# A change to a kernel

A Trainium2 kernel in Tile. Each change is traced through the code before it is run; then its result is given, and at the end why.

## The inputs

From the reference program:

~~~python
D_MODEL = 1024
BATCH = 1
SEQ = 1024
DEPTH = 2
DEC_BATCH = 8
DEC_SEQ = 8
PAST_LEN = 2048
PAGE_SIZE = 128
HEAD_DIM = 64
N_HEADS = 8
N_KV_HEADS = 2
GQA_GROUP = N_HEADS // N_KV_HEADS
D_ATTN = N_HEADS * HEAD_DIM
D_KV = N_KV_HEADS * HEAD_DIM
WINDOW = 128
BLOCK = 128
D_CONV = D_MODEL // 2
CONV_WIDTH = 31
POOL_WINDOWS = (2, 4, 8, 16)
N_POOL_GROUPS = len(POOL_WINDOWS)
POOL_GROUP_DIM = D_MODEL // N_POOL_GROUPS
POOL_BUF = max(POOL_WINDOWS) - 1
D_FF = -(-(8 * D_MODEL) // (3 * 256)) * 256
N_EVEN = (DEPTH + 1) // 2
N_ODD = DEPTH // 2
D_IN_EVEN = 2 * D_CONV + D_ATTN + 2 * D_KV
RMS_EPS = 1e-6
LN_EPS = 1e-5
NEG_INF = -1e30
kernel_name = 'hybrid_conv_swa_pool_decoder_step'
_drawn_inputs = setup_inputs
def setup_inputs(seed: int = 0) -> dict:
    key = jax.random.key(seed)
    ks = jax.random.split(key, 24)
    f32 = jnp.float32
    def nrm(k, shape, scale):
        return jax.random.normal(k, shape, f32) * scale
    win_buf = min(WINDOW, PAST_LEN)
    return {
        'x_prompt': nrm(ks[0], (BATCH, SEQ, D_MODEL), 1.0),
        'x_sample': nrm(ks[1], (DEC_BATCH, DEC_SEQ, D_MODEL), 1.0),
        'cache_conv': nrm(ks[2], (N_EVEN, DEC_BATCH, CONV_WIDTH - 1, D_CONV), 0.5),
        'cache_k': nrm(ks[3], (N_EVEN, DEC_BATCH, win_buf, N_KV_HEADS, HEAD_DIM), 1.0),
        'cache_v': nrm(ks[4], (N_EVEN, DEC_BATCH, win_buf, N_KV_HEADS, HEAD_DIM), 1.0),
        'state_pool': nrm(ks[5], (N_ODD, DEC_BATCH, POOL_BUF, D_MODEL), 1.0),
        'norm_mix': 1.0 + nrm(ks[6], (DEPTH, D_MODEL), 0.02),
        'norm_ffn': 1.0 + nrm(ks[7], (DEPTH, D_MODEL), 0.02),
        'w_in': nrm(ks[8], (N_EVEN, D_MODEL, D_IN_EVEN), D_MODEL ** -0.5),
        'q_norm': 1.0 + nrm(ks[9], (N_EVEN, HEAD_DIM), 0.02),
        'k_norm': 1.0 + nrm(ks[10], (N_EVEN, HEAD_DIM), 0.02),
        'sinks': nrm(ks[11], (N_EVEN, N_HEADS), 0.5),
        'w_dw': nrm(ks[12], (N_EVEN, CONV_WIDTH, D_CONV), CONV_WIDTH ** -0.5),
        'b_dw': nrm(ks[13], (N_EVEN, D_CONV), 0.02),
        'conv_norm_g': 1.0 + nrm(ks[14], (N_EVEN, D_CONV), 0.02),
        'conv_norm_b': nrm(ks[15], (N_EVEN, D_CONV), 0.02),
        'w_out': nrm(ks[16], (N_EVEN, D_CONV + D_ATTN, D_MODEL), (D_CONV + D_ATTN) ** -0.5),
        'w_pool': nrm(ks[17], (N_ODD, N_POOL_GROUPS, POOL_GROUP_DIM, POOL_GROUP_DIM), POOL_GROUP_DIM ** -0.5),
        'pool_scale': 1.0 + nrm(ks[18], (N_ODD, D_MODEL), 0.02),
        'w_gate': nrm(ks[19], (DEPTH, D_MODEL, D_FF), D_MODEL ** -0.5),
        'w_up': nrm(ks[20], (DEPTH, D_MODEL, D_FF), D_MODEL ** -0.5),
        'w_down': nrm(ks[21], (DEPTH, D_FF, D_MODEL), D_FF ** -0.5),
    }
def setup_inputs(seed=0):
    import zlib
    import numpy as np
    out = dict(_drawn_inputs(seed))
    spreads = {}
    factors = {'norm_ffn': 3.126,
     'q_norm': 25.55,
     'sinks': 165.458,
     'b_dw': 3.269,
     'conv_norm_g': 5.577,
     'conv_norm_b': 6.514,
     'pool_scale': 73.244}
    for name, (base, spread) in spreads.items():
        noise = np.random.default_rng([zlib.crc32(name.encode()), seed]).standard_normal(out[name].shape)
        drawn = base * np.exp(spread * noise) if base else spread * noise
        out[name] = __import__('jax').numpy.asarray(drawn.astype(out[name].dtype))
    for name, factor in factors.items():
        out[name] = (out[name] * factor).astype(out[name].dtype)
    return out
~~~

## The kernel

This version passes the check below.

~~~python
from collections import deque
from contextlib import ExitStack
import numpy as np
import concourse.bass as bass
import concourse.tile as tile
from concourse import mybir
from concourse.masks import make_identity
F32 = mybir.dt.float32
F32R = mybir.dt.float32r
BF16 = mybir.dt.bfloat16
AF = mybir.ActivationFunctionType
ALU = mybir.AluOpType
PSUM = bass.MemoryType.PSUM
P = 128
D = 1024
KT = D // P
SEQ = 1024
DEC = 8
NS = DEC * DEC
FF = 2816
FT = FF // P
CW = 31
HALO = CW - 1
CT = 4
HD = 64
NH = 8
WIN = 128
PB = 15
RMS_EPS = 1e-6
LN_EPS = 1e-5
NEG = -1e30
C0 = (0, 384, 768)
CWID = (384, 384, 320)
NC = 3
PC = (384, 384, 256)
HALF = (slice(0, 64), slice(64, 128))
IN_FIRST = ['a0', 'g0', 'k', 'a1', 'g1', 'v', 'q0', 'q1', 'q2', 'q3']
IN_FILL = ['a2', 'g2', 'a3', 'g3']
NB = 2
APART = (0, 3)
HEAD = (0, 2)
TAIL = (2, 0)
PRE = (False, True, True)
SS_PE = (False, True, True)
LATE = (False, False, False)
SQ_EARLY = (True, False, False)
EXTS_LATE = False
NT = 6
LAG = 4000.0
NORM_DVE = 0
CONV_LOW = 3000
POOL_LOW = 300
PRM = {}
def _prm_layout():
    at = 0
    for name, n in (('norm_mix', 2 * KT), ('norm_ffn', 2 * KT), ('pool_scale', KT), ('w_dw', CT * CW), ('b_dw', CT),
                    ('cn_g', CT), ('cn_b', CT), ('qg', 1), ('kg', 1), ('sinks', NH), ('sink_rows', 1), ('rcnt', 4 * 16)):
        PRM[name] = at
        at += n
    return at
NPRM = _prm_layout()
def _plan(layer):
    def mid(f):
        return [(n, layer, j) for j in range(f, f + NB) for n in ('gate', 'up')] + [('down', layer, j) for j in range(f, f + NB)]
    def apart(f, n):
        u, before = [], []
        for i in list(range(n)) * NC:
            g = f + i * NB
            gu = [(m, layer, j) for j in range(g, g + NB) for m in ('gate', 'up')]
            u += gu[:2] + before + gu[2:]
            before = [('down', layer, j) for j in range(g, g + NB)]
        return u + before
    h, t = HEAD[layer], TAIL[layer]
    u = apart(0, h) if h else []
    last = FT - t * NB
    for f in range(h * NB, last, NB):
        u += mid(f)
    if t:
        u += apart(last, t)
    return u
def _units():
    u = [('in', n) for n in IN_FIRST + IN_FILL]
    u += [('out', k) for k in range(KT)]
    return u + _plan(0) + [('pool', 0), ('pool', 1)] + _plan(1)
UNITS = _units()
def r32(ap):
    return ap.bitcast(F32)
class Paced:
    def __init__(self, engine, rate, fixed):
        self.engine, self.rate, self.fixed, self.t = engine, rate, fixed, 0.0
    def __getattr__(self, name):
        f = getattr(self.engine, name)
        def call(*a, **k):
            if name in ('matmul', 'transpose'):
                src = k.get('rhs', k.get('in_'))
                n = 1
                for d in (src.shape[1:] if name == 'matmul' else [P]):
                    n *= d
                self.t += n / 2.4 * (1 if src.dtype == F32R else 4) + 3
            else:
                n = 1
                for d in (k['out'] if 'out' in k else a[0]).shape[1:]:
                    n *= d
                self.t += n * self.rate + self.fixed
            return f(*a, **k)
        return call
class Weights:
    def __init__(self, nc, w_ap, raw_pool):
        self.nc, self.w, self.raw = nc, w_ap, raw_pool
        self.slots, self.kept = deque(), []
        self.loaded, self.next, self.ahead = deque(), 0, 1
    def add_pool(self, pool, n, name):
        self.slots.extend((pool, f"{name}{i}") for i in range(n))
    def load(self, convert=True):
        nc = self.nc
        if self.next >= len(UNITS):
            return
        slot = self.slots.popleft()
        pool, nm = slot
        raw = self.raw.tile([P, 1024], F32, tag="raw", name="raw")
        hi = pool.tile([P, 1024], F32R, tag=nm + "h", name="whi")
        lo = pool.tile([P, 1024], F32R, tag=nm + "l", name="wlo")
        nc.sync.dma_start(out=raw, in_=self.w[self.next])
        unit = UNITS[self.next]
        scale = 0.5 if unit[0] == 'in' and unit[1][0] == 'a' else 1.0
        if unit[0] != 'pool':
            self.slots.append(slot)
        else:
            self.kept.append(slot)
        self.loaded.append((hi, lo))
        self.next += 1
        def conv():
            self.S.activation(hi, raw, AF.Copy, scale=scale)
            if scale == 1.0:
                self.V.tensor_tensor(lo, raw, r32(hi), ALU.subtract)
            else:
                self.V.scalar_tensor_tensor(lo, raw, scale, r32(hi), ALU.mult, ALU.subtract)
        if not convert:
            return conv
        conv()
    def release(self):
        self.slots.extend(self.kept)
        self.kept = []
    def take(self, n):
        while len(self.loaded) < n + self.ahead and self.next < len(UNITS):
            self.load()
        return [self.loaded.popleft() for _ in range(n)]
class Act:
    def __init__(self, pool, c):
        w = CWID[c]
        self.hi, self.lo = [None, None], [None, None]
        for h in range(2):
            self.hi[h] = pool.tile([P, 4, w], F32R, tag=f"xh{c}{h}", name=f"xh{c}{h}")
            self.lo[h] = pool.tile([P, 4, w], F32R, tag=f"xl{c}{h}", name=f"xl{c}{h}")
    def __call__(self, kt):
        return self.hi[kt // 4][:, kt % 4, :], self.lo[kt // 4][:, kt % 4, :]
def body(tc, I, O):
    with ExitStack() as ctx:
        ctx.enter_context(tc.manual_schedule(engines={mybir.EngineType.PE}))
        _body(ctx, tc, I, O)
def _body(ctx, tc, I, O):
    nc = tc.nc
    V, S, T, G = Paced(nc.vector, 1.04, 65), Paced(nc.scalar, 0.85, 190), Paced(nc.tensor, 0, 0), nc.gpsimd
    cp = ctx.enter_context(tc.tile_pool(name="const", bufs=1))
    xp = ctx.enter_context(tc.tile_pool(name="xp", bufs=1))
    tp = ctx.enter_context(tc.tile_pool(name="tp", bufs=1))
    wraw = ctx.enter_context(tc.tile_pool(name="wraw", bufs=2))
    wa = ctx.enter_context(tc.tile_pool(name="wa", bufs=1))
    ps = ctx.enter_context(tc.tile_pool(name="ps", bufs=7, space=PSUM))
    st = ctx.enter_context(tc.tile_pool(name="st", bufs=1, space=PSUM))
    W = Weights(nc, I['w'], wraw)
    W.V, W.S = V, S
    W.add_pool(wa, 3, "wa")
    prm = cp.tile([P, NPRM], F32, name="prm")
    def pcol(name, i=0, n=1):
        return prm[:, PRM[name] + i:PRM[name] + i + n]
    def tmp():
        return tp.tile([P, 384], F32, tag="t", bufs=NT, name="t")
    def small(n):
        return tp.tile([P, 8], F32, tag="sm", bufs=8, name="sm")[:, :n]
    def bank():
        return ps.tile([P, 512], F32, tag="ps", name="ps")
    def sbank():
        return st.tile([P, 512], F32, tag="st", name="st")
    later, bg = [], deque()
    def flush():
        todo, later[:] = list(later), []
        for f in todo:
            f()
        pump()
    def pump(slack=0.0):
        while bg and V.t < T.t + slack:
            bg.popleft()()
        V.t = max(V.t, T.t - LAG)
    def low(n):
        return tc.high_priority(offset=-n)
    def mm3(out, pairs):
        n = len(pairs)
        for i, ((wh, wl), (xh, xl)) in enumerate(pairs):
            T.matmul(out=out, lhsT=wh, rhs=xh, start=i == 0, stop=False)
            T.matmul(out=out, lhsT=wh, rhs=xl, start=False, stop=False)
            T.matmul(out=out, lhsT=wl, rhs=xh, start=False, stop=i == n - 1)
        flush()
    def wcol(u, k):
        cs = slice(k * P, (k + 1) * P)
        return u[0][:, cs], u[1][:, cs]
    def split(dst, src):
        S.activation(dst[0], src, AF.Copy)
        V.tensor_tensor(dst[1], src, r32(dst[0]), ALU.subtract)
    def split_scaled(dst, src, g):
        S.activation(dst[0], src, AF.Identity, scale=g)
        V.scalar_tensor_tensor(dst[1], src, g, r32(dst[0]), ALU.mult, ALU.subtract)
    def rsqrt_of(r, p, w, e, then=None):
        r0 = tp.tile([P, 384], F32, tag="r0", bufs=1, name="r0")[:, :w]
        ev = (RMS_EPS, LN_EPS)[e]
        S.activation(r0, p, AF.Abs_reciprocal_sqrt, scale=-2.0, bias=eps[:, e:e + 1])
        S.activation(r, r0, AF.Square)
        def newton():
            V.scalar_tensor_tensor(r, p, -0.5 * ev, r, ALU.add, ALU.mult)
            V.scalar_tensor_tensor(r, r, 1.5, r0, ALU.add, ALU.mult)
            if then is not None:
                then()
        later.append(newton)
    class Norm:
        def __init__(self, c):
            self.c, self.w, self.n = c, CWID[c], 0
        def feed(self, src):
            if self.n == 0:
                self.sum = tp.tile([P, 384], F32, tag="ss", bufs=1, name="ss")[:, :self.w]
                S.activation(self.sum, src, AF.Square)
            else:
                q = tmp()[:, :self.w]
                S.activation(q, src, AF.Square)
                V.tensor_tensor(self.sum, self.sum, q, ALU.add)
            self.n += 1
        def on_pe(self, src):
            b = bank()[:, :self.w]
            for kt in range(KT):
                q = tmp()[:, :self.w]
                S.activation(q, src[:, kt, :], AF.Square)
                T.matmul(out=b, lhsT=ones_d, rhs=q, start=kt == 0, stop=kt == KT - 1)
            self.rs = tp.tile([P, 384], F32, tag=f"rs{self.c}", bufs=1, name="rs")[:, :self.w]
            rsqrt_of(self.rs, b, self.w, 0)
        def finish(self, then=None):
            self.rs = tp.tile([P, 384], F32, tag=f"rs{self.c}", bufs=1, name="rs")[:, :self.w]
            b = sbank()[:, :self.w]
            T.matmul(out=b, lhsT=ones_d, rhs=self.sum, start=True, stop=True)
            rsqrt_of(self.rs, b, self.w, 0, then)
    conv = tc.tile_pool(name="conv", bufs=1, side="right")
    cvp = conv.__enter__()
    acc = [cvp.tile([P, SEQ + NS], F32, tag=f"acc{i}", name=f"acc{i}") for i in range(CT)]
    convx = tc.tile_pool(name="convx", bufs=2, side="right")
    cxp = convx.__enter__()
    X = [Act(xp, c) for c in range(NC)]
    norms = [None] * NC
    Y = [None] * NC
    kv_pool = tc.tile_pool(name="kv", bufs=1)
    kvp = kv_pool.__enter__()
    kz = kvp.tile([P, 2, SEQ + NS], F32, name="kz")
    v_tok = kvp.tile([P, 9, P], F32, name="v_tok")
    x0_pool = tc.tile_pool(name="x0", bufs=1)
    x0p = x0_pool.__enter__()
    ones_d = cp.tile([P, P], F32, name="ones_d")
    V.memset(ones_d, -0.5 / D)
    eps = cp.tile([P, 2], F32, name="eps")
    V.memset(eps[:, 0:1], RMS_EPS)
    V.memset(eps[:, 1:2], LN_EPS)
    ones_h = cp.tile([P, P], F32, name="ones_h")
    V.memset(ones_h, 0.0)
    V.memset(ones_h[0:HD, 0:HD], -0.5 / HD)
    V.memset(ones_h[HD:P, HD:P], -0.5 / HD)
    ident = cp.tile([P, P], F32, name="ident")
    make_identity(nc, ident)
    ones_v = cp.tile([P, P], F32, name="ones_v")
    V.memset(ones_v, -0.5 / 512)
    x0, w0 = [], []
    for c in range(NC):
        x0.append(x0p.tile([P, KT, CWID[c]], F32, tag=f"x0{c}", name=f"x0{c}"))
        for k in range(0, KT, 2):
            nc.sync.dma_start(out=x0[c][:, k:k + 2, :], in_=I[f'x{c}'][:, k:k + 2, :])
            if c == 0 and k == 0:
                G.dma_start(out=prm, in_=I['prm'])
            if c == 0 and k in (0, 4, 6):
                w0.append(W.load(False))
    G.memset(kz[HD:P, 0, :], 0.0)
    G.memset(kz[0:HD, 1, :], 0.0)
    for kt in range(KT):
        if kt in (1, 4):
            w0.pop(0)()
        split_scaled(X[0](kt), x0[0][:, kt, :], pcol('norm_mix', kt))
    def squares(c):
        norms[c] = Norm(c)
        if not SS_PE[c]:
            for kt in range(KT):
                norms[c].feed(x0[c][:, kt, :])
    def measure(c):
        def scale():
            for kt in range(KT):
                V.tensor_tensor(x0[c][:, kt, :], x0[c][:, kt, :], norms[c].rs, ALU.mult)
                split_scaled(X[c](kt), x0[c][:, kt, :], pcol('norm_mix', kt))
        if SS_PE[c]:
            norms[c].on_pe(x0[c])
        else:
            norms[c].finish()
        if PRE[c]:
            later.append(scale)
    def scaled(b, c):
        if PRE[c]:
            return b
        t = tmp()[:, :CWID[c]]
        V.tensor_tensor(t, b, norms[c].rs, ALU.mult)
        return t
    V.tensor_scalar(pcol('qg'), pcol('qg'), HD ** -0.5, None, ALU.mult)
    def conv_taps(ct, e, es, t0, t1, then=None):
        s = acc[ct][:, SEQ:].rearrange("p (b t) -> p b t", b=DEC)
        left[ct] += CW
        def tap(k):
            left[ct] -= 1
            wk = pcol('w_dw', ct * CW + k)
            todo = [(acc[ct][:, t0:t1], e[:, t0 + k:t1 + k])]
            if t1 == SEQ:
                todo.append((s, es[:, :, k:k + DEC]))
            for dst, src in todo:
                if k == 0:
                    V.tensor_scalar(dst, src, wk, pcol('b_dw', ct), ALU.mult, ALU.add)
                else:
                    V.scalar_tensor_tensor(dst, src, wk, dst, ALU.mult, ALU.add)
        for k in range(CW):
            bg.append(lambda k=k: tap(k))
        if then is not None:
            bg.append(then)
    ln_done = [False] * NC
    left = [0] * CT
    def take_y(c):
        if Y[c] is None:
            Y[c] = Act(xp, c)
    def ln_start(c):
        w = CWID[c]
        cs = slice(C0[c], C0[c] + w)
        mb = bank()[:, :w]
        for ct in range(CT):
            T.matmul(out=mb, lhsT=ones_v, rhs=acc[ct][:, cs], start=ct == 0, stop=ct == CT - 1)
        def center():
            sqs = []
            for ct in range(CT):
                V.scalar_tensor_tensor(acc[ct][:, cs], mb, 2.0, acc[ct][:, cs], ALU.mult, ALU.add)
                sq = tmp()[:, :w]
                S.activation(sq, acc[ct][:, cs], AF.Square)
                sqs.append(sq)
            later.append(lambda: var(sqs))
        def var(sqs):
            vb = bank()[:, :w]
            for ct in range(CT):
                T.matmul(out=vb, lhsT=ones_v, rhs=sqs[ct], start=ct == 0, stop=ct == CT - 1)
            r = tp.tile([P, 384], F32, tag="r", bufs=1, name="r")[:, :w]
            rsqrt_of(r, vb, w, 1, lambda: out(r))
        def out(r):
            ts = []
            take_y(c)
            for ct in range(CT):
                t = tmp()[:, :w]
                V.tensor_tensor(t, acc[ct][:, cs], r, ALU.mult)
                S.activation(t, t, AF.Silu, scale=pcol('cn_g', ct), bias=pcol('cn_b', ct))
                ts.append(t)
            for ct in range(CT):
                split(Y[c](4 + ct), ts[ct])
            ln_done[c] = True
        later.append(center)
    def project(u, c):
        b = bank()[:, :CWID[c]]
        mm3(b, [(wcol(u, k), X[c](k)) for k in range(KT)])
        return b
    class Glu:
        def __init__(self, ct):
            self.ct = ct
            while ct > 1 and left[ct - 2]:
                if bg:
                    bg.popleft()()
                else:
                    flush()
            self.e = cxp.tile([P, HALO + SEQ], F32, tag="ext", bufs=2, name="ext")
            self.es = cxp.tile([P, DEC, HALO + DEC], F32, tag="exts", bufs=2, name="exts")
            V.memset(self.e[:, 0:HALO], 0.0)
            G.dma_start(out=self.es[:, :, 0:HALO], in_=I['cconv'][:, ct])
            self.u = W.take(2)
        def a(self, c):
            self.b = project(self.u[0], c)
        def g(self, c):
            b, bg_ = self.b, project(self.u[1], c)
            if self.ct == 0 and c == 0:
                measure(0)
            later.append(lambda: self.out(c, b, bg_))
        def out(self, c, b, bg_):
            e, es, w = self.e, self.es, CWID[c]
            th = tmp()[:, :w]
            S.activation(th, scaled(bg_, c), AF.Tanh, scale=0.5)
            ar = scaled(b, c)
            pump(1300.0)
            V.scalar_tensor_tensor(e[:, HALO + C0[c]:HALO + C0[c] + PC[c]], th[:, :PC[c]], 1.0, ar[:, :PC[c]], ALU.add, ALU.mult)
            if c == 2:
                V.scalar_tensor_tensor(es[:, :, HALO:], th[:, 256:320].rearrange("p (b t) -> p b t", b=DEC), 1.0,
                                       ar[:, 256:320].rearrange("p (b t) -> p b t", b=DEC), ALU.add, ALU.mult)
            if self.ct in APART:
                conv_taps(self.ct, e, es, C0[c], C0[c] + PC[c],
                          (lambda: later.append(lambda: ln_start(c))) if self.ct == 3 else None)
            elif c == 2:
                conv_taps(self.ct, e, es, 0, SEQ)
            if c == 2:
                G.dma_start(out=O['conv_p'][:, self.ct], in_=e[:, SEQ:])
                G.dma_start(out=O['conv_s'][:, self.ct], in_=es[:, :, DEC:])
    def head_norm(b, c, dsts, g):
        w = CWID[c]
        us, sq = scaled(b, c), tmp()[:, :w]
        S.activation(sq, us, AF.Square)
        def fin():
            m = sbank()[:, :w]
            T.matmul(out=m, lhsT=ones_h, rhs=sq, start=True, stop=True)
            r = tp.tile([P, 384], F32, tag="r", bufs=1, name="r")[:, :w]
            def out():
                for rows, dst in dsts:
                    V.scalar_tensor_tensor(dst, us[rows], g[rows], r[rows], ALU.mult, ALU.mult)
            rsqrt_of(r, m, w, 0, out)
        later.append(fin)
    def values(b, c):
        w = CWID[c]
        if PRE[c]:
            vt = tmp()[:, :w]
            S.activation(vt, b, AF.Copy)
        else:
            vt = scaled(b, c)
        if c == 2:
            G.dma_start(out=O['v_p'], in_=vt[:, 128:256])
            G.dma_start(out=O['v_s'], in_=vt[:, 256:320])
        def fin():
            tb = bank()
            nf = PC[c] // P
            for j in range(nf):
                T.transpose(out=tb[:, j * P:(j + 1) * P], in_=vt[:, j * P:(j + 1) * P], identity=ident)
            S.activation(v_tok[:, 3 * c:3 * c + nf, :], tb[:, :nf * P].rearrange("p (j d) -> p j d", d=P), AF.Copy)
            if c == 2:
                tb = bank()
                T.transpose(out=tb[0:NS, 0:P], in_=vt[:, 256:320], identity=ident)
                S.activation(v_tok[0:NS, 8, :], tb[0:NS, 0:P], AF.Copy)
        later.append(fin)
    def heads(name, u, c):
        b = project(u, c)
        w, o = CWID[c], C0[c]
        if name == 'k':
            head_norm(b, c, [(HALF[kv], kz[HALF[kv], kv, o:o + w]) for kv in range(2)], pcol('kg'))
        elif name == 'v':
            values(b, c)
        else:
            head_norm(b, c, [(slice(0, P), q_sb[:, int(name[1]), o:o + w])], pcol('qg'))
    gl = Glu(0)
    u, = W.take(1)
    for c in range(NC):
        gl.a(c)
        if c == 0:
            squares(0)
        if c + 1 < NC and SQ_EARLY[c + 1]:
            squares(c + 1)
        gl.g(c)
        if c + 1 < NC and not SQ_EARLY[c + 1]:
            squares(c + 1)
        if c + 1 < NC and not LATE[c + 1]:
            measure(c + 1)
        if c == 0:
            w0.pop(0)()
        heads('k', u, c)
        if c + 1 < NC and LATE[c + 1]:
            measure(c + 1)
            flush()
    flush()
    x0_pool.__exit__(None, None, None)
    att = tc.tile_pool(name="att", bufs=1)
    ap = att.__enter__()
    q_sb = ap.tile([P, 4, SEQ + NS], F32, name="q_sb")
    bias = ap.tile([P, NH, 2 * P], BF16, name="bias")
    bias_s = ap.tile([P, 4, 192], BF16, name="bias_s")
    for i in range(2):
        bt = ap.tile([P, 4, 256], F32, tag="P", bufs=2, name="P")
        nc.sync.dma_start(out=bt, in_=I['bias'][:, 4 * i:4 * i + 4])
        S.activation(bias[:, 4 * i:4 * i + 4], bt, AF.Copy)
    bt = ap.tile([P, 4, 256], F32, tag="P", bufs=2, name="P")
    nc.sync.dma_start(out=bt[:, :, :192], in_=I['bias_s'])
    S.activation(bias_s, bt[:, :, :192], AF.Copy)
    qbd = ap.tile([P, DEC, 2, 32], F32, name="qbd")
    G.memset(qbd, 0.0)
    for name in IN_FIRST[3:]:
        if name[0] == 'a':
            gl = Glu(int(name[1]))
            for c in range(NC):
                gl.a(c)
                gl.g(c)
        elif name[0] != 'g':
            u, = W.take(1)
            for c in range(NC):
                heads(name, u, c)
    fill = deque()
    for ct in (2, 3):
        gl = []
        def open_glu(ct=ct, gl=gl):
            gl.append(Glu(ct))
        for c in range(NC):
            def fa(c=c, gl=gl, open_glu=open_glu):
                if not gl:
                    open_glu()
                gl[0].a(c)
            fill.append(fa)
            fill.append(lambda c=c, gl=gl: gl[0].g(c))
    def filler():
        if fill:
            fill.popleft()()
        else:
            flush()
    G.dma_start(out=O['k_old'], in_=I['ck_nat'])
    G.dma_start(out=O['v_old'], in_=I['cv_nat'])
    ck = ap.tile([P, DEC, P], F32, tag="P", bufs=2, name="P")
    nc.sync.dma_start(out=ck, in_=I['ck'])
    cv = ap.tile([P, DEC, P], F32, tag="PT", bufs=2, name="PT")
    nc.sync.dma_start(out=cv, in_=I['cv'])
    filler()
    filler()
    k_new = ap.tile([P, P], F32, name="k_new")
    for kv, rows in enumerate(HALF):
        G.dma_start(out=O['k_p'][rows], in_=kz[rows, kv, SEQ - P:SEQ])
        G.dma_start(out=O['k_s'][rows], in_=kz[rows, kv, SEQ:])
        S.activation(k_new[rows, 0:NS], kz[rows, kv, SEQ:], AF.Copy)
        S.activation(k_new[rows, NS:], kz[rows, kv, 0:P - NS], AF.Copy)
    def softmax(pt, m, sink, n, w):
        es_, den = small(4), small(4)
        V.tensor_scalar(m, m, -1.0, None, ALU.mult)
        V.tensor_tensor(es_, m, sink, ALU.add)
        for g in range(n):
            S.activation(pt[:, g, :w], pt[:, g, :w], AF.Exp, bias=m[:, g:g + 1], accum_out=den[:, g:g + 1])
        S.activation(es_, es_, AF.Exp)
        def over():
            V.tensor_tensor(den, den, es_, ALU.add)
            V.reciprocal(den, den)
            for g in range(n):
                if g < NORM_DVE:
                    V.tensor_scalar(pt[:, g, :w], pt[:, g, :w], den[:, g:g + 1], None, ALU.mult)
                else:
                    S.activation(pt[:, g, :w], pt[:, g, :w], AF.Identity, scale=den[:, g:g + 1])
        later.append(over)
    for kv in range(2):
        rows = slice(kv * HD, kv * HD + HD)
        V.tensor_copy(qbd[rows, :, kv, :].rearrange("p b (g t) -> p b g t", g=4),
                      q_sb[rows, :, SEQ:].rearrange("p g (b t) -> p b g t", b=DEC))
    p_s = ap.tile([P, 4, 192], F32, tag="P", bufs=2, name="P")
    m_s = small(4)
    for t in range(4):
        b = bank()
        for bb in range(2):
            T.matmul(out=b[bb * 64:bb * 64 + 64, 0:P], lhsT=qbd[:, 2 * t + bb].rearrange("p v r -> p (v r)"),
                     rhs=ck[:, 2 * t + bb, :], start=True, stop=True)
        T.matmul(out=b[:, P:2 * P], lhsT=qbd[:, 2 * t:2 * t + 2].rearrange("p b v r -> p (b v r)"), rhs=k_new,
                 start=True, stop=True)
        V.tensor_tensor_reduce(out=p_s[:, t, 0:192], in0=b[:, 0:192], in1=bias_s[:, t, :], scale=1.0, scalar=pcol('sink_rows'),
                               op0=ALU.add, op1=ALU.max, accum_out=m_s[:, t:t + 1])
    softmax(p_s, m_s, pcol('sink_rows').broadcast_to([P, 4]), 4, 192)
    filler()
    pts = ap.tile([P, 2, 512], F32, tag="PT", bufs=2, name="PT")
    tb, tb2 = bank(), bank()
    for t in range(4):
        T.transpose(out=tb[:, t * P:(t + 1) * P], in_=p_s[:, t, 0:P], identity=ident)
        T.transpose(out=tb2[0:NS, t * P:(t + 1) * P], in_=p_s[:, t, P:192], identity=ident)
    S.activation(pts[:, 0, :], tb, AF.Copy)
    V.tensor_copy(pts[0:NS, 1, :], tb2[0:NS, :])
    def sample_out():
        av = bank()
        for b in range(DEC):
            T.matmul(out=av[:, b * 64:b * 64 + 64], lhsT=cv[:, b, :], rhs=pts[:, 0, b * 64:b * 64 + 64], start=b == 0,
                     stop=False, skip_group_check=True)
        T.matmul(out=av, lhsT=v_tok[0:NS, 8, :], rhs=pts[0:NS, 1, :], start=False, stop=True, skip_group_check=True)
        for kv in range(2):
            rows = slice(kv * HD, kv * HD + HD)
            src = av[rows, :].rearrange("p (b v g t) -> p v g b t", b=DEC, v=2, g=4)[:, kv]
            dst = q_sb[rows, :, SEQ:].rearrange("p g (b t) -> p g b t", b=DEC)
            for g in range(4):
                S.activation(dst[:, g], src[:, g], AF.Copy)
    steps = [(n, gp) for n in range(8) for gp in range(2)]
    probs, pts_of, avs = {}, {}, {}
    def scores(i):
        n, gp = steps[i]
        nk = P if n == 0 else 2 * P
        pt = probs[i] = ap.tile([P, 4, 256], F32, tag="P", bufs=2, name="P")
        m = small(4)
        for gi in range(2):
            g = 2 * gp + gi
            b = bank().rearrange("p (v k) -> p v k", v=2)
            T.matmul(out=b[:, :, :nk], lhsT=q_sb[:, g, n * P:(n + 1) * P], rhs=kz[:, :, (n + 1) * P - nk:(n + 1) * P],
                     start=True, stop=True)
            for kv in range(2):
                V.tensor_tensor_reduce(out=pt[:, 2 * gi + kv, :nk], in0=b[:, kv, :nk], in1=bias[:, 2 * g + kv, 256 - nk:],
                                       scale=1.0, scalar=pcol('sinks', 2 * g + kv), op0=ALU.add, op1=ALU.max,
                                       accum_out=m[:, 2 * gi + kv:2 * gi + kv + 1])
        softmax(pt, m, pcol('sinks', gp * 4, 4), 4, nk)
    def turn(i):
        n, gp = steps[i]
        pt = probs.pop(i)
        ptt = pts_of[i] = ap.tile([P, 2, 2, 2, P], F32, tag="PT", bufs=2, name="PT")
        for j in range(1 if n == 0 else 2):
            tb = bank()
            for x in range(4):
                T.transpose(out=tb[:, x * P:(x + 1) * P], in_=pt[:, x, j * P:(j + 1) * P], identity=ident)
            S.activation(ptt[:, j], tb.rearrange("p (g v q) -> p v g q", g=2, v=2), AF.Copy)
    def values_out(i):
        n, gp = steps[i]
        nh = 1 if n == 0 else 2
        if gp == 0:
            avs[n] = bank()
        ptt, av = pts_of.pop(i), avs[n]
        for j in range(nh):
            for kv, rows in enumerate(HALF):
                T.matmul(out=av[rows, gp * 256:gp * 256 + 256], lhsT=v_tok[:, n + 1 - nh + j, rows],
                         rhs=ptt[:, j, kv].rearrange("p g q -> p (g q)"), start=j == 0, stop=j == nh - 1,
                         skip_group_check=True)
        if gp == 1:
            S.activation(q_sb[:, :, n * P:(n + 1) * P], av.rearrange("p (g q) -> p g q", g=4), AF.Copy)
    scores(0)
    filler()
    sample_out()
    scores(1)
    def attn_split(c):
        take_y(c)
        src = q_sb[:, :, C0[c]:C0[c] + CWID[c]]
        split((Y[c].hi[0], Y[c].lo[0]), src)
    for i in range(16):
        if i != 15:
            filler()
        if i == 14:
            attn_split(0)
        turn(i)
        if i + 2 < 16:
            scores(i + 2)
        values_out(i)
    while fill:
        filler()
    attn_split(1)
    attn_split(2)
    convx.__exit__(None, None, None)
    att.__exit__(None, None, None)
    kv_pool.__exit__(None, None, None)
    rp = ctx.enter_context(tc.tile_pool(name="res", bufs=1))
    wb = ctx.enter_context(tc.tile_pool(name="wb", bufs=1))
    W.add_pool(wb, 3, "wb")
    W.ahead = 2
    res = []
    for c in range(NC):
        r = rp.tile([P, KT, CWID[c]], F32, name=f"res{c}")
        nc.sync.dma_start(out=r, in_=I[f'x{c}'])
        res.append(r)
    def kblock(units, src, c, after=None):
        for o in range(KT):
            b = bank()[:, :CWID[c]]
            mm3(b, [(wcol(u, o), src(j)) for j, u in enumerate(units)])
            V.tensor_tensor(res[c][:, o, :], b, res[c][:, o, :], ALU.add)
            if after is not None:
                after(c, o)
    def feed(c, o, gname, goff):
        if o == 0:
            norms[c] = Norm(c)
            X[c] = Act(xp, c)
        split_scaled(X[c](o), res[c][:, o, :], pcol(gname, goff + o))
        norms[c].feed(res[c][:, o, :])
    ua = W.take(3)
    for c in range(NC):
        kblock(ua, Y[c], c)
    while bg or any(left):
        if bg:
            bg.popleft()()
        else:
            flush()
    W.ahead = 0
    uc = W.take(5)
    W.ahead = 2
    for c in range(NC):
        while not ln_done[c]:
            flush()
        kblock(uc, lambda j, c=c: Y[c](3 + j), c, after=lambda c, o: later.append(lambda: feed(c, o, 'norm_ffn', 0)))
        if c < NC - 1:
            later.append(lambda c=c: later.append(norms[c].finish))
    flush()
    flush()
    conv.__exit__(None, None, None)
    hp = ctx.enter_context(tc.tile_pool(name="h", bufs=1, side="right"))
    def gate_up(ug, uu, h, j, c):
        w = CWID[c]
        bg = bank()[:, :w]
        mm3(bg, [(wcol(ug, k), X[c](k)) for k in range(KT)])
        if not hasattr(norms[c], 'rs'):
            norms[c].finish()
            flush()
        rs = norms[c].rs
        t, t2 = tmp()[:, :w], tmp()[:, :w]
        V.tensor_tensor(t, bg, rs, ALU.mult)
        S.activation(t, t, AF.Silu)
        bu = bank()[:, :w]
        mm3(bu, [(wcol(uu, k), X[c](k)) for k in range(KT)])
        V.tensor_tensor(t2, bu, rs, ALU.mult)
        V.tensor_tensor(t, t, t2, ALU.mult)
        split((h[0][:, j, :w], h[1][:, j, :w]), t)
    def hidden(i):
        return [hp.tile([P, NB, 384], F32R, tag=f"h{n}{i}", name=f"h{n}{i}") for n in 'hl']
    def hsrc(h, c):
        return lambda j: (h[0][:, j, :CWID[c]], h[1][:, j, :CWID[c]])
    def ffn(layer, before, after, done):
        def apart(n, final):
            wait = []
            for c in range(NC):
                if not final:
                    before(c)
                for b in range(n):
                    h = hidden(len(seen) % 2)
                    seen.append(h)
                    for j in range(NB):
                        gate_up(*W.take(2), h, j, c)
                        if wait:
                            wait.pop()()
                    def finish(h=h, c=c, b=b):
                        last = final and b == n - 1
                        kblock(W.take(NB), hsrc(h, c), c, after=after if last else None)
                        if last:
                            done(c)
                    wait.append(finish)
            wait.pop()()
        seen = []
        head, tail = HEAD[layer], TAIL[layer]
        if head:
            apart(head, False)
        else:
            for c in range(NC):
                before(c)
        end = FT // NB - tail
        for b in range(head, end):
            hs = [hidden(c) for c in range(NC)]
            last = not tail and b == end - 1
            for j in range(NB):
                ug, uu = W.take(2)
                for c in range(NC):
                    gate_up(ug, uu, hs[c], j, c)
            ud = W.take(NB)
            for c in range(NC):
                kblock(ud, hsrc(hs[c], c), c, after=after if last else None)
                if last:
                    done(c)
        if tail:
            apart(tail, True)
    hist = [hp.tile([P, 16 + PB + 384], F32, name=f"hist{i}") for i in range(2)]
    for t in hist:
        V.memset(t[:, 0:16], 0.0)
    ext = [t[:, 16:] for t in hist]
    halo = hp.tile([P, KT, PB], F32, name="halo")
    V.memset(halo, 0.0)
    def sums(e, g, n):
        cur, wd = e, 1
        for lev in range(g + 1):
            lo = PB - (2 ** (g + 1) - 2 * wd)
            nx = ptmp()
            if len(e.shape) == 3:
                nx = nx[:, :DEC * (PB + n)].rearrange("p (b t) -> p b t", b=DEC)
                V.tensor_tensor(nx[:, :, lo:], cur[:, :, lo:], cur[:, :, lo - wd:PB + n - wd], ALU.add)
            else:
                V.tensor_tensor(nx[:, lo:PB + n], cur[:, lo:PB + n], cur[:, lo - wd:PB + n - wd], ALU.add)
            cur, wd = nx, 2 * wd
        return cur, 1.0 / wd
    def pool_in(c):
        norms[c].finish()
        flush()
        X[c] = Act(xp, c)
        with low(POOL_LOW):
            r = norms[c].rs
            n = PC[c]
            for kt in range(KT):
                g = kt // 2
                gain = pcol('norm_mix', KT + kt)
                e, d = ext[kt % 2], ptmp()
                V.tensor_copy(e[:, 0:PB], halo[:, kt, :])
                V.scalar_tensor_tensor(e[:, PB:PB + n], res[c][:, kt, :n], gain, r[:, :n], ALU.mult, ALU.mult)
                V.tensor_copy(halo[:, kt, :], e[:, n:n + PB])
                s, inv = ptmp(), 0.5 / 2 ** g
                w = 2 * 2 ** g
                if g == 0:
                    V.tensor_tensor(s[:, PB:PB + n], e[:, PB:PB + n], e[:, PB - 1:PB - 1 + n], ALU.add)
                else:
                    V.tensor_tensor_scan(s[:, 0:PB + n], e[:, 0:PB + n], hist[kt % 2][:, 16 - w:16 - w + PB + n], 0.0,
                                         ALU.add, ALU.subtract)
                V.scalar_tensor_tensor(d[:, 0:n], s[:, PB:PB + n], inv, e[:, PB:PB + n], ALU.mult, ALU.subtract)
                if c == 0:
                    t = small16()
                    V.tensor_tensor(t, s[:, PB:PB + 16], pcol('rcnt', 16 * g, 16), ALU.mult)
                    V.tensor_tensor(d[:, 0:16], t, e[:, PB:PB + 16], ALU.subtract)
                if c == 2:
                    es = ptmp()[:, :DEC * (PB + DEC)].rearrange("p (b t) -> p b t", b=DEC)
                    G.dma_start(out=es[:, :, 0:PB], in_=I['spool'][:, kt])
                    V.scalar_tensor_tensor(es[:, :, PB:], res[c][:, kt, 256:].rearrange("p (b t) -> p b t", b=DEC), gain,
                                           r[:, 256:].rearrange("p (b t) -> p b t", b=DEC), ALU.mult, ALU.mult)
                    s, inv = sums(es, g, DEC)
                    V.scalar_tensor_tensor(d[:, 256:320].rearrange("p (b t) -> p b t", b=DEC), s[:, :, PB:], inv,
                                           es[:, :, PB:], ALU.mult, ALU.subtract)
                    G.dma_start(out=O['pool_s'][:, kt], in_=es[:, :, DEC:])
                split(X[c](kt), d[:, :CWID[c]])
            if c == 2:
                G.dma_start(out=O['pool_p'], in_=halo)
    def small16():
        return hp.tile([P, 16], F32, tag="s16", bufs=2, name="s16")
    def ptmp():
        return hp.tile([P, 400], F32, tag="pt", bufs=4, name="pt")
    up = []
    def pool_mix(c):
        d = X[c]
        for o in range(KT):
            g = o // 2
            b = bank()[:, :CWID[c]]
            mm3(b, [(wcol(up[g // 2], ((g % 2) * 2 + k) * 2 + o % 2), d(2 * g + k)) for k in range(2)])
            V.scalar_tensor_tensor(res[c][:, o, :], b, pcol('pool_scale', o), res[c][:, o, :], ALU.mult, ALU.add)
            feed(c, o, 'norm_ffn', KT)
        if c == NC - 1:
            W.release()
    def feed_sq(c, o):
        if o == 0:
            norms[c] = Norm(c)
        norms[c].feed(res[c][:, o, :])
    def emit_y(c, o):
        if o % 2 == 1:
            nc.sync.dma_start(out=O[f'y{c}'][:, o - 1:o + 1, :], in_=res[c][:, o - 1:o + 1, :])
    ffn(0, lambda c: None, feed_sq, lambda c: later.append(lambda: pool_in(c)))
    flush()
    up.extend(W.take(2))
    ffn(1, pool_mix, emit_y, lambda c: None)
_OUT = {'conv_p': (P, CT, HALO), 'conv_s': (P, CT, DEC, HALO), 'k_p': (P, P), 'v_p': (P, P), 'k_s': (P, NS), 'v_s': (P, NS),
        'k_old': (DEC, 120, P), 'v_old': (DEC, 120, P), 'pool_p': (P, KT, PB), 'pool_s': (P, KT, DEC, PB),
        'y0': (P, KT, 384), 'y1': (P, KT, 384), 'y2': (P, KT, 320)}
def layout(inp):
    f = np.float32
    A = {}
    x = np.concatenate([inp['x_prompt'][0], inp['x_sample'].reshape(NS, D)], 0)
    xt = x.T.reshape(KT, P, SEQ + NS).transpose(1, 0, 2)
    for c in range(NC):
        A[f'x{c}'] = xt[:, :, C0[c]:C0[c] + CWID[c]]
    def kcols(w):
        return w.reshape(KT, P, P).transpose(1, 0, 2).reshape(P, KT * P)
    w_in = inp['w_in'][0]
    w_out = inp['w_out'][0]
    heads = w_out[512:].reshape(2, 4, HD, D)
    units = []
    for u in UNITS:
        if u[0] == 'in':
            n = u[1]
            if n[0] == 'a':
                w = w_in[:, int(n[1]) * P:int(n[1]) * P + P]
            elif n[0] == 'g':
                w = w_in[:, 512 + int(n[1]) * P:512 + int(n[1]) * P + P]
            elif n[0] == 'q':
                j = int(n[1])
                w = np.concatenate([w_in[:, 1024 + j * HD:1024 + (j + 1) * HD], w_in[:, 1024 + (4 + j) * HD:1024 + (5 + j) * HD]], 1)
            elif n == 'k':
                w = w_in[:, 1536:1664]
            else:
                w = w_in[:, 1664:1792]
            units.append(kcols(w))
        elif u[0] == 'out':
            k = u[1]
            units.append(heads[:, k].reshape(P, D) if k < 4 else w_out[(k - 4) * P:(k - 3) * P])
        elif u[0] in ('gate', 'up'):
            w = inp['w_gate' if u[0] == 'gate' else 'w_up'][u[1]]
            units.append(kcols(w[:, u[2] * P:(u[2] + 1) * P]))
        elif u[0] == 'down':
            units.append(inp['w_down'][u[1]][u[2] * P:(u[2] + 1) * P])
        else:
            w = inp['w_pool'][0][2 * u[1]:2 * u[1] + 2]
            units.append(w.reshape(2, 2, P, 256).transpose(2, 0, 1, 3).reshape(P, 1024))
    A['w'] = np.stack(units)
    def cols(v):
        return v.reshape(-1, P).T
    prm = np.zeros((P, NPRM), f)
    def put(name, a):
        prm[:, PRM[name]:PRM[name] + a.shape[1]] = a
    put('norm_mix', cols(inp['norm_mix']))
    put('norm_ffn', cols(inp['norm_ffn']))
    put('pool_scale', cols(inp['pool_scale']))
    put('w_dw', inp['w_dw'][0].reshape(CW, CT, P).transpose(2, 1, 0).reshape(P, CT * CW))
    put('b_dw', cols(inp['b_dw']))
    put('cn_g', cols(inp['conv_norm_g']))
    put('cn_b', cols(inp['conv_norm_b']))
    put('qg', np.tile(inp['q_norm'][0], 2)[:, None])
    put('kg', np.tile(inp['k_norm'][0], 2)[:, None])
    put('sinks', np.tile(inp['sinks'][0].reshape(2, 4).T.reshape(1, NH), (P, 1)))
    put('sink_rows', np.tile(np.repeat(inp['sinks'][0], DEC), 2)[:, None])
    pos = np.arange(16)
    put('rcnt', np.tile(np.concatenate([1.0 / np.minimum(w, pos + 1) for w in (2, 4, 8, 16)]).astype(f)[None], (P, 1)))
    A['prm'] = prm
    slopes = np.array([2.0 ** -(h + 1) for h in range(NH)])
    i, j = np.arange(P)[:, None], np.arange(2 * P)[None]
    dist = P + i - j
    ok = (dist >= 0) & (dist < WIN)
    by_g = slopes.reshape(2, 4).T.reshape(1, NH, 1)
    A['bias'] = np.where(ok[:, None], -by_g * dist[:, None], NEG).astype(f)
    bs = np.full((4, 2, NH, DEC, 192), NEG, f)
    t = np.arange(DEC)[:, None]
    for tl in range(4):
        for bb in range(2):
            b = 2 * tl + bb
            dist = np.full((DEC, 192), -1.0)
            dist[:, :P] = P + t - np.arange(P)[None]
            dist[:, P + b * DEC:P + (b + 1) * DEC] = t - np.arange(DEC)[None]
            ok = (dist >= 0) & (dist < WIN)
            bs[tl, bb] = np.where(ok[None], -slopes[:, None, None] * dist[None], NEG)
    A['bias_s'] = bs.reshape(4, P, 192).transpose(1, 0, 2)
    A['cconv'] = inp['cache_conv'][0].reshape(DEC, HALO, CT, P).transpose(3, 2, 0, 1)
    ck, cv = inp['cache_k'][0].reshape(DEC, WIN, P), inp['cache_v'][0].reshape(DEC, WIN, P)
    A['ck'] = ck.transpose(2, 0, 1)
    A['cv'] = cv.transpose(1, 0, 2)
    A['ck_nat'] = ck[:, DEC:]
    A['cv_nat'] = cv[:, DEC:]
    A['spool'] = inp['state_pool'][0].reshape(DEC, PB, KT, P).transpose(3, 2, 0, 1)
    return {k: np.ascontiguousarray(v) for k, v in A.items()}
def unlayout(r):
    y = np.concatenate([r['y0'], r['y1'], r['y2']], 2)
    y = y.transpose(2, 1, 0).reshape(SEQ + NS, D)
    c = np.ascontiguousarray
    def kv_s(old, new):
        new = new.T.reshape(DEC, DEC, P)
        return c(np.concatenate([old, new], 1).reshape(1, DEC, WIN, 2, HD))
    return (c(y[:SEQ].reshape(1, SEQ, D)), c(y[SEQ:].reshape(DEC, DEC, D)),
            c(r['conv_p'].transpose(2, 1, 0).reshape(1, 1, HALO, 512)),
            c(r['k_p'].T.reshape(1, 1, WIN, 2, HD)), c(r['v_p'].T.reshape(1, 1, WIN, 2, HD)),
            c(r['pool_p'].transpose(2, 1, 0).reshape(1, 1, PB, D)),
            c(r['conv_s'].transpose(2, 3, 1, 0).reshape(1, DEC, HALO, 512)),
            kv_s(r['k_old'], r['k_s']), kv_s(r['v_old'], r['v_s']),
            c(r['pool_s'].transpose(2, 3, 1, 0).reshape(1, DEC, PB, D)))
def kernel(**inputs):
    import concourse.bacc as bacc
    from concourse.bass_utils import run_bass_kernel_spmd
    arrays = layout({k: np.asarray(v) for k, v in inputs.items()})
    nc = bacc.Bacc("TRN2", target_bir_lowering=False, num_devices=1)
    ins = {k: nc.dram_tensor(k, a.shape, F32, kind="ExternalInput").ap() for k, a in arrays.items()}
    outs = {k: nc.dram_tensor("o_" + k, s, F32, kind="ExternalOutput").ap() for k, s in _OUT.items()}
    with tile.TileContext(nc) as tc:
        body(tc, ins, outs)
    r = run_bass_kernel_spmd(nc, [arrays], core_ids=[0])
    return unlayout({k: r.results[0]["o_" + k] for k in _OUT})
~~~

## The check

Each version is built for the chip and then run in the instruction-level simulator with its race detector on. The run must end, and the outputs must be finite and agree with the reference within bounds. A version can fail by a data race, a semaphore race, a deadlock, NaN or inf, wrong values, a read of memory that it has not written, or a refusal by the build. The simulator fills memory that was never written with NaN and refuses most reads of bytes that still belong to an earlier tile. Tile gives a tile its slot at its first write; tiles of one tag take their slots in the order in which the code first writes them, while other ready work may be reordered; a deadlock over slots is found when the kernel is built. The race detector takes semaphore waits and drains, with what follows from them, as order. Queue order serves between TensorE's matmuls and transposes, except in the row-tile case below; on another engine it does not order a compute instruction's write after an earlier compute instruction's read, whatever the distance. It also counts as data races, when nothing orders them, two engines on one PSUM bank and 32-partition quadrant, reads included; two matmuls from different row tiles of one tiling mode into one bank and quadrant; and two Pool instructions in which different Q7 cores both read or both write the same 16 partitions, the cores being counted from each operand's start partition. A wait on an engine's compute instruction covers its earlier compute instructions. Most reads of SBUF or PSUM bytes last written under another tensor's name are refused, padding included.

## Change 1, to the kernel above

~~~diff
--- before.py
+++ after.py
@@ -38,8 +38,8 @@
 IN_FILL = ['a2', 'g2', 'a3', 'g3']
 NB = 2
 APART = (0, 3)
-HEAD = (0, 2)
-TAIL = (2, 0)
+HEAD = (0, 1)
+TAIL = (1, 0)
 PRE = (False, True, True)
 SS_PE = (False, True, True)
 LATE = (False, False, False)
@@ -62,26 +62,30 @@
 def _plan(layer):
     def mid(f):
         return [(n, layer, j) for j in range(f, f + NB) for n in ('gate', 'up')] + [('down', layer, j) for j in range(f, f + NB)]
-    def apart(f, n):
+    def apart(f, n, early):
         u, before = [], []
         for i in list(range(n)) * NC:
             g = f + i * NB
             gu = [(m, layer, j) for j in range(g, g + NB) for m in ('gate', 'up')]
-            u += gu[:2] + before + gu[2:]
+            if early and i == 0:
+                u += before + gu
+            else:
+                u += gu[:2] + before + gu[2:]
             before = [('down', layer, j) for j in range(g, g + NB)]
         return u + before
     h, t = HEAD[layer], TAIL[layer]
-    u = apart(0, h) if h else []
+    u = apart(0, h, True) if h else []
     last = FT - t * NB
     for f in range(h * NB, last, NB):
         u += mid(f)
     if t:
-        u += apart(last, t)
+        u += apart(last, t, False)
     return u
 def _units():
     u = [('in', n) for n in IN_FIRST + IN_FILL]
     u += [('out', k) for k in range(KT)]
-    return u + _plan(0) + [('pool', 0), ('pool', 1)] + _plan(1)
+    first = _plan(0)
+    return u + first[:-NB] + [('pool', 0), ('pool', 1)] + first[-NB:] + _plan(1)
 UNITS = _units()
 def r32(ap):
     return ap.bitcast(F32)
@@ -705,12 +709,13 @@
         return [hp.tile([P, NB, 384], F32R, tag=f"h{n}{i}", name=f"h{n}{i}") for n in 'hl']
     def hsrc(h, c):
         return lambda j: (h[0][:, j, :CWID[c]], h[1][:, j, :CWID[c]])
-    def ffn(layer, before, after, done):
-        def apart(n, final):
-            wait = []
+    def ffn(layer, before, after, done, pending=()):
+        def apart(n, final, wait):
             for c in range(NC):
                 if not final:
                     before(c)
+                    if wait:
+                        wait.pop()()
                 for b in range(n):
                     h = hidden(len(seen) % 2)
                     seen.append(h)
@@ -724,11 +729,11 @@
                         if last:
                             done(c)
                     wait.append(finish)
-            wait.pop()()
-        seen = []
+            return wait
+        seen = [None] * layer
         head, tail = HEAD[layer], TAIL[layer]
         if head:
-            apart(head, False)
+            apart(head, False, pending).pop()()
         else:
             for c in range(NC):
                 before(c)
@@ -746,7 +751,7 @@
                 if last:
                     done(c)
         if tail:
-            apart(tail, True)
+            return apart(tail, True, [])
     hist = [hp.tile([P, 16 + PB + 384], F32, name=f"hist{i}") for i in range(2)]
     for t in hist:
         V.memset(t[:, 0:16], 0.0)
@@ -825,10 +830,9 @@
     def emit_y(c, o):
         if o % 2 == 1:
             nc.sync.dma_start(out=O[f'y{c}'][:, o - 1:o + 1, :], in_=res[c][:, o - 1:o + 1, :])
-    ffn(0, lambda c: None, feed_sq, lambda c: later.append(lambda: pool_in(c)))
-    flush()
+    pending = ffn(0, lambda c: None, feed_sq, lambda c: later.append(lambda: pool_in(c)))
     up.extend(W.take(2))
-    ffn(1, pool_mix, emit_y, lambda c: None)
+    ffn(1, pool_mix, emit_y, lambda c: None, pending)
 _OUT = {'conv_p': (P, CT, HALO), 'conv_s': (P, CT, DEC, HALO), 'k_p': (P, P), 'v_p': (P, P), 'k_s': (P, NS), 'v_s': (P, NS),
         'k_old': (DEC, 120, P), 'v_old': (DEC, 120, P), 'pool_p': (P, KT, PB), 'pool_s': (P, KT, DEC, PB),
         'y0': (P, KT, 384), 'y1': (P, KT, 384), 'y2': (P, KT, 320)}
~~~

### Trace

1. The diff, in order.
 - `HEAD = (0, 1)`, `TAIL = (1, 0)`: each apart section covers one block of `NB` = 2 tiles.
 - `_plan.apart` gains `early`: for i == 0 the down units go before all four gate/up units. This touches the DRAM weight order.
 - `_units`: the two pool units move in front of the last two layer 0 down units.
 - `ffn` gains `pending`. `apart` takes `wait`, pops it after `before(c)`, and returns it. `seen = [None] * layer` alters the tags h{n}{0/1}.
 - The tail returns its open `finish`. The `flush()` after `ffn(0, ...)` goes, and `pending` goes to layer 1. Tags in reach: h, xh/xl, rs, `ss`, `st`, `ps`, `t`.

2. Unit order against takes, layer 0. FT = 22, so `last` = 20 and the mid blocks start at f = 0, 2, ..., 18. The tail list is c0: g20 u20 g21 u21; c1: g20 u20, d20 d21, g21 u21; c2: the same; then d20 d21. The code for c0 takes 2 and 2 with `wait` empty. For c1 it takes 2, runs finish(c0), which takes 2 downs, then takes 2; c2 repeats that. The final downs stay in `pending`. The list now reads pool0, pool1, d20, d21, and the code does `up.extend(W.take(2))` and later takes the downs in the pending finish. The orders agree.

3. Layer 1 head. The plan is c0: g0 u0 g1 u1; c1: d0 d1, g0 u0 g1 u1; c2: the same; then d0 d1, then mid from f = 2. The code: c0 runs `pool_mix(0)`, then the pending finish (d20 d21), then four takes. c1 runs `pool_mix(1)`, finish(c0) with d0 d1, then four takes. c2 likewise, then `.pop()()`. The orders agree. `layout` builds `w` from UNITS, so the contents follow.

4. Do the hidden tiles collide? Layer 0's tail uses hidden(0), hidden(1), hidden(0), so the pending `h` holds tag index 0. In layer 1 `seen` has length 1, so c0 uses hidden(1), c1 hidden(0), c2 hidden(1). The pending finish reads index 0 before c1 writes it, and finish(c0) reads index 1 before c2 writes it. This closes.

5. Is X[0] ready for `pool_mix(0)`? finish(c0) runs after c1's first `gate_up` and calls `done(0)`, which appends pool_in(0). The next `mm3` flush, in c1's second `gate_up`, runs it. pool_in(1) likewise runs in c2's second `gate_up`. Both come before `pool_mix(0)` and `pool_mix(1)`. pool_in(2) cannot be appended until the pending finish has run. It must run before `pool_mix(2)`, and many flushes lie between. Data availability closes.

6. Is `res[2]` complete when pool_in(2) reads it? `kblock` adds the last downs into `res[2]` before `done(2)`, so tracked dependencies order this. Closes.

7. Tag `ss`, one slot: `tp.tile([P, 384], F32, tag="ss", bufs=1, ...)` in `Norm.feed` at n == 0. Its last reader is `T.matmul(out=b, lhsT=ones_d, rhs=self.sum, ...)` in `Norm.finish`. Can two norms be open at once? In layer 0's tail, the c0 sum is filled in finish(c0) and read in pool_in(0) at the next flush. The c1 sum is first written in finish(c1), later. One is open at a time there.

8. The same at the seam between layers. `pool_mix(0)` calls `feed(0, o, 'norm_ffn', KT)` for o = 0..7. At o = 0, `norms[0] = Norm(0)` and sum A is written into the `ss` slot. Nothing in `pool_mix` calls finish. Next comes `if wait: wait.pop()()`, the pending finish for c2. Its `kblock` calls `feed_sq(2, 0)`, which makes `norms[2] = Norm(2)` and does `S.activation(self.sum, src, AF.Square)` into sum B, also tag `ss`. B's first write needs A's slot, so it waits for A's last reader. Could a flush inside this `kblock` finish norm 0? `later` holds no finish for it. The only place is `gate_up`: `if not hasattr(norms[c], 'rs'): norms[c].finish()`.

9. Is late reading of A enough to let B proceed? By itself, yes: the down matmuls do not read B, their seven `ps` banks drain through the adds into `res[2]`, and other ready vector work may go around the blocked squares. The order in which A's and B's readers are emitted decides.

10. Following it. After the pending kblock, `done(2)` appends pool_in(2) to `later`. Then `gate_up(g0, u0, h, 0, 0)` runs:
 - `mm3(bg, ...)` emits 24 matmuls on X[0] and ends with `flush()`.
 - That flush runs pool_in(2), whose first line is `norms[c].finish()` with c = 2. It emits the ones_d matmul with rhs = B into `sbank()`.
 - Only after `mm3` returns does the `hasattr` test find norms[0] without `rs` and emit the ones_d matmul with rhs = A into the next `sbank()`.
 In TensorE program order, matmul(B) therefore comes before matmul(A).

11. Is that order binding? `body` enters `tc.manual_schedule(engines={mybir.EngineType.PE})`, which leaves TensorE in the written order, and the Trainium skill's TensorE page says matmuls start and complete in program order. Even apart from that, tag `st` has one slot (`bufs=1`), and its tiles are first written in code order: c2's statistics bank before c0's. matmul(A) writes the later `st` tile, so it cannot come before matmul(B).

12. The cycle: square into B waits for the `ss` slot of A; A is released only after matmul(A); matmul(A) stands behind matmul(B); matmul(B) reads B, which needs the square. No alternative slot exists, because `ss` has bufs=1.

13. Did the old order avoid this? There, finish(c2) and a `flush()` that ran pool_in(2), hence matmul(B), stood before `ffn(1, ...)` and so before sum A was opened. The removed flush and the moved finish are exactly what interleaves them.

14. Remaining places. Weight slots: three `wa` plus three `wb`, two kept by the pool units until `W.release()` in `pool_mix(2)`, leaving four. The largest need is `take(2)` with `ahead` = 2, which is 4 loaded, so `popleft` finds a slot. No tile shape grows, and no new operand kind appears.

15. Weighing. Unit order, hidden tags and weight slots hold. The `ss` cycle does not depend on timing: code order fixes it on every schedule, and it should be found as a slot deadlock when the kernel is built, before any value is computed. The forecast is a deadlock.

Verdict before the run: it deadlocks (chance of passing: 4 in 100).

### Result

The version deadlocked.

~~~text
DeadlockException: Deadlock detected!
Tile ss_10712 (needed by I-10713, InstActivation from kernel.py::109) is waiting for a slot of tag 'ss' (without tag= or offset=, a tile's tag is its name) of pool 'tp' (bufs=1); all of that tag's slots are held by ss_10599.
Tile t_10788 (needed by I-10789, InstActivation from kernel.py::109) is waiting for a slot of tag 't' (without tag= or offset=, a tile's tag is its name) of pool 'tp' (bufs=6); all of that tag's slots are held by t_10722, t_10733, t_10744, t_10755, t_10766, t_10777.
Tile whi_11043 (needed by I-11046, InstActivation from kernel.py::109) is waiting for a slot of tag 'wb1h' of pool 'wb' (bufs=1); all of that tag's slots are held by whi_10699.
Tile raw_11219 (needed by I-11222, InstDMACopy from kernel.py::127) is waiting for a slot of tag 'raw' (without tag= or offset=, a tile's tag is its name) of pool 'wraw' (bufs=2); all of that tag's slots are held by raw_11042, raw_11213.
Tile whi_11214 (needed by I-11217, InstActivation from kernel.py::109) is waiting for a slot of tag 'wa1h' of pool 'wa' (bufs=1); all of that tag's slots are held by whi_10794.
If the tiles on a line above must be live at the same time, raise bufs= for their tag or give some of them another tag.
  line 944, in kernel: with tile.TileContext(nc) as tc:
~~~

## Trying a fix

Steps 8, 10 and 12 found it: ss_10712 is sum B of c2, ss_10599 sum A of norm 0, and bufs=1. The repair must emit matmul(A) before matmul(B); queuing the finish in `pool_mix` puts it into the pending block's first flush.

~~~diff
--- before.py
+++ after.py
@@ -822,4 +822,5 @@
             V.scalar_tensor_tensor(res[c][:, o, :], b, pcol('pool_scale', o), res[c][:, o, :], ALU.mult, ALU.add)
             feed(c, o, 'norm_ffn', KT)
+        later.append(norms[c].finish)
         if c == NC - 1:
             W.release()
~~~

The first `mm3` of the pending `kblock` now flushes matmul(A), before `feed_sq(2, 0)` opens sum B; the second flushes its Newton step. So `ss`, `st` and `r0` free before pool_in(2) needs them, and `gate_up` finds `rs`. For c = 1 and 2 the popped finish gives the same flushes. No tile grows. The remaining risk is a second wait hidden by the first, in the weight or `t` slots; their orders recount cleanly. Chance of passing: 88 in 100.

The patched version passed the check.

The pass confirms that the patch cures the slot cycle; it does not show that this placement was the sole one, and the patched version was not run on a chip. "The repair must emit matmul(A) before matmul(B)" is too strong: a separate slot for one sum also breaks the cycle. With the statistics matmul moved, the pending block's later down matmuls stand behind it on TensorE, and so behind sum A.

## Why change 1 failed

A one-slot tile is given to its next user only after the last reader of the present one. If that reader stands, on an engine kept in written order, behind an instruction that needs the next tile, no schedule exists. The limit comes from `bufs=1` in `Norm.feed`, the order from `tc.manual_schedule(engines={mybir.EngineType.PE})`. Before the change, the last `finish` of layer 0 and the `pool_in(2)` that it queued ran before `pool_mix(0)` opened sum A, so one sum was closed before the next opened.

On a chip. The build stops while the instructions are being ordered, so no program exists and nothing reaches a chip.

The trace in hindsight. Steps 8 and 10 to 12 decided it, and they hold. The message confirms the tag, the pool, `bufs=1` and a blocked activation; which sum each tile is follows from the code.

The six held `t` slots fit the squares of the pending block for `o` = 1 to 6, whose adds wait for sum B; the square for `o` = 7 is the one that waits for a slot. The listed weight and `raw` waits were consequences, since the patched version passes with those slots unchanged.

That pass also supports steps 2 to 6, whose unit order and hidden tags the patch left alone. Step 14 reaches the right end by a loose route: `load` appends the slot of every unit but the pool ones at once, so the count of loaded units is not what keeps `popleft` supplied.

The last sentence of step 13 is wrong about the flush. Kept in its place, `flush()` would not find `pool_in(2)` in `later`, because the pending finish has not run by then. In the old order without it, the first `mm3` of `pool_mix(0)` would still flush `pool_in(2)` before `feed` opens sum A. The moved finish alone interleaves the two sums.

To carry over. When deferred work is moved across a phase boundary, list each tag opened on both sides whose slots can all be held there, the one-slot tags first. Compare the order in which the tiles are first written with the order in which their last readers are emitted on an engine kept in program order.
